# A change to a kernel

A Trainium2 kernel in raw Bass. Each change is traced through the code before it is run; then its result is given, and at the end why.

## The inputs

From the reference program:

~~~python
D_MODEL = 1024
BATCH = 1
SEQ = 1024
DEPTH = 2
D_MIX = D_MODEL
A_WIDTH = D_MIX // 2
A_GROUPS = 8
A_GDIM = A_WIDTH // A_GROUPS
CHUNK = 128
B_HEADS = 8
HEAD_DIM = (D_MIX - A_WIDTH) // B_HEADS
B_WIDTH = B_HEADS * HEAD_DIM
IDX_HEADS = 8
IDX_DIM = HEAD_DIM
TOPK_MAX = 256
Q_BLOCK = 128
ROPE_THETA = 10000.0
LN_EPS = 1e-5
ALPHA = (2.0 * DEPTH) ** 0.25
BETA = (8.0 * DEPTH) ** -0.25
SPLITS = (A_WIDTH, A_WIDTH, A_WIDTH, B_WIDTH, HEAD_DIM, HEAD_DIM, B_WIDTH,
          IDX_HEADS * IDX_DIM, IDX_DIM, IDX_HEADS)
D_IN = sum(SPLITS)
SPLIT_POINTS = tuple(int(p) for p in np.cumsum(SPLITS)[:-1])
DEPTH_2 = 1
GRID_W = 64
PLE_DIM = 256
ATT_HEADS = 8
ATT_KV_HEADS = 2
HEAD_DIM_2 = 128
DN_HEADS = 8
DN_DK = 128
DN_DV = 128
CONV_K = 5
CHUNK_2 = 64
EPS = 1e-6
ATT_W = ATT_HEADS * HEAD_DIM_2
KV_W = ATT_KV_HEADS * HEAD_DIM_2
DN_KW = DN_HEADS * DN_DK
DN_VW = DN_HEADS * DN_DV
_drawn_inputs = setup_inputs
def setup_inputs(seed=0):
    out = dict(first_inputs(seed))
    for name, value in second_inputs(seed + 1).items():
        if name != "x":
            out[name + "_2"] = value
    return out
def setup_inputs(seed=0):
    import zlib
    import numpy as np
    out = dict(_drawn_inputs(seed))
    spreads = {}
    factors = {'v_norm_g': 8.0,
     'v_norm_b': 8.0,
     'b_spatial': 8.0,
     'norm_pre_2': 2.885,
     'q_norm_2': 8.0,
     'k_norm_2': 8.0,
     'dn_norm_2': 21.26,
     'norm_post_2': 13.985,
     'ple_norm_2': 18.176}
    for name, (base, spread) in spreads.items():
        noise = np.random.default_rng([zlib.crc32(name.encode()), seed]).standard_normal(out[name].shape)
        drawn = base * np.exp(spread * noise) if base else spread * noise
        out[name] = __import__('jax').numpy.asarray(drawn.astype(out[name].dtype))
    for name, factor in factors.items():
        out[name] = (out[name] * factor).astype(out[name].dtype)
    return out
~~~

## The kernel

This version passes the check below. Parts that the changes do not touch are left out, as marked.

~~~python
from contextlib import ExitStack
import numpy as np
import concourse.bass as bass
from concourse import mybir
F32 = mybir.dt.float32
F32R = mybir.dt.float32r
I32 = mybir.dt.int32
U32 = mybir.dt.uint32
ALU = mybir.AluOpType
ACT = mybir.ActivationFunctionType
AX = mybir.AxisListType.X
P = 128
SEQ = 1024
D = 1024
NT = SEQ // P
KC = D // P
HALF = 512
DEPTH = 2
A_W = 512
GROUPS = 8
GD = A_W // GROUPS
HEADS = 8
# ... lines 23 to 76 left out
class Core:
    def __init__(self, nc, t, keep):
        self.nc, self.t, self.keep, self.n = nc, t, keep, 0
        self.sems = []
        self.out_stored = [nc.alloc_semaphore(f"out_stored{i}") for i in range(3)]
        self.ps = keep.enter_context(nc.psum_tensor("psum", [P, 8, HALF], F32))
    def sem(self, name):
        self.n += 1
        self.sems.append(self.nc.alloc_semaphore(f"{name}_{self.n}"))
        return self.sems[-1]
# ... lines 87 to 91 left out
    def sb(self, ctx, name, shape, dt=F32, side="left"):
        self.n += 1
        return ctx.enter_context(self.nc.sbuf_tensor(name, shape, dt, side=side))
# ... lines 95 to 163 left out
class FirstTile:
    def __init__(self, k, ctx, l):
# ... lines 166 to 173 left out
        self.power = k.sb(ctx, f"power_first_{l}", [P, 1], side="right")
        (self.s_x, self.s_w, self.s_st, self.s_mv, self.s_pow, self.s_rstd, self.s_xn, self.s_xT, self.s_hf) = (
# ... lines 176 to 184 left out
    def stats(self, dve):
        dve.wait_ge(self.s_x, 16)
        for i in range(2):
            dve.bn_stats(self.st[:, i, :], self.x[:, i * HALF:(i + 1) * HALF]).then_inc(self.s_st, 1)
        dve.wait_ge(self.s_st, 2)
        dve.bn_aggr(self.mv[:, :], self.st[:, :, :]).then_inc(self.s_mv, 1)
    def rstd(self, pool):
        pool.memset(self.power[:, :], -0.5).then_inc(self.s_pow, 1)
        pool.wait_ge(self.s_mv, 1)
        pool.tensor_scalar(self.rs[:, :], self.mv[:, 1:2], LN_EPS, None, ALU.add).then_inc(self.s_pow, 1)
        pool.wait_ge(self.s_pow, 2)
        pool.tensor_tensor(self.rs[:, :], self.rs[:, :], self.power[:, :], ALU.pow).then_inc(self.s_rstd, 1)
# ... lines 197 to 211 left out
class InputsAhead:
    def __init__(self, k, ctx):
# ... lines 214 to 220 left out
        self.power = k.sb(ctx, "fpow_ahead", [P, 1], side="right")
        (self.s_np, self.s_sx, self.s_pow, self.s_rx, self.s_xn, self.s_xT, self.s_hf, self.s_hi, self.s_lo, self.s_st,
# ... lines 223 to 252 left out
    def rstd(self, pool, n):
        if n == 0:
            pool.memset(self.power[:, :], -0.5).then_inc(self.s_pow, 1)
        pool.wait_ge(self.s_sx, n + 1)
        pool.tensor_scalar(self.rs[:, n:n + 1], self.ss[:, n:n + 1], 1.0 / D, EPS, ALU.mult, ALU.add).then_inc(self.s_pow, 1)
        pool.wait_ge(self.s_pow, n + 2)
        pool.tensor_tensor(self.rs[:, n:n + 1], self.rs[:, n:n + 1], self.power[:, :], ALU.pow).then_inc(self.s_rx, 1)
# ... lines 260 to 275 left out
    def split(self, dve):
        dve.wait_ge(self.s_hi, 1)
        dve.tensor_tensor(self.hs0[:, 1], self.hf[:, :].rearrange("p (c q) -> p c q", q=P), self.hs0[:, 0].bitcast(F32),
                          ALU.subtract).then_inc(self.s_lo, 1)
    def store_h(self, sp):
        sp.wait_ge(self.s_hf, 1)
        sp.dma_start(self.k.t["hTd"][:, :, 0:P], self.hf[:, :].rearrange("p (c q) -> p c q", q=P)).then_inc(self.s_st, 16)
def stage_conditioning(k, first):
    nc, t, ps = k.nc, k.t, k.ps
    with ExitStack() as ctx:
# ... lines 286 to 298 left out
        block = ctx.enter_context(nc.Block())
# ... lines 300 to 365 left out
def stage_index_inputs(k, l, x_in, h, first):
    nc, t, ps = k.nc, k.t, k.ps
    XB = 2
    with ExitStack() as ctx:
# ... lines 370 to 377 left out
        power = k.sb(ctx, f"power_{l}", [P, 1])
# ... lines 379 to 388 left out
        s_mm, s_rope, s_rT, s_out, s_ch, s_pow = (k.sem(n) for n in
                                                  ("projected", "roped", "ropedT", "kept", "dve_chain", "pow_chain"))
        s_hf, s_hi, s_lo = k.sem("hT_float"), k.sem("hT_hi"), k.sem("hT_lo")
# ... lines 392 to 398 left out
        block = ctx.enter_context(nc.Block())
# ... lines 400 to 417 left out
        def _(pool):
            pool.memset(power[:, :], -0.5).then_inc(s_pow, 1)
            pool.wait_ge(s_pow, 1)
            cd.clear(pool)
            def split_hT(n):
                pool.wait_ge(s_hi, n + 1)
                tk = slice(n * P, (n + 1) * P)
                pool.tensor_tensor(h.hT[:, 1, :, tk], hf[n % 2], h.hT[:, 0, :, tk].bitcast(F32),
                                   ALU.subtract).then_inc(s_lo, 1)
            for n in range(1, NT):
                pool.wait_ge(s_mv, n)
                pool.tensor_scalar(rstd[:, n:n + 1], mv[:, n, 1:2], LN_EPS, None, ALU.add).then_inc(s_pow, 1)
                pool.wait_ge(s_pow, n + 1)
                pool.tensor_tensor(rstd[:, n:n + 1], rstd[:, n:n + 1], power[:, :], ALU.pow).then_inc(s_rstd, 1)
# ... lines 432 to 434 left out
        def _(pe):
# ... lines 436 to 445 left out
            def project(n):
# ... lines 447 to 462 left out
                mm.then_inc(s_mm, 1)
# ... lines 464 to 481 left out
        def _(act):
            def modulate(n):
                act.wait_ge(s_xT, n)
                if n >= 2:
                    act.wait_ge(s_mm, n - 1)
                    act.wait_ge(s_lo, n - 1)
# ... lines 488 to 513 left out
        def _(dve):
# ... lines 515 to 524 left out
            def rope(n):
                dve.wait_ge(s_mm, n + 1)
# ... lines 527 to 564 left out
                if n:
                    gather(n - 1, 1)
                    rope(n - 1)
                    gather(n - 1, 2)
# ... lines 569 to 575 stand in the diff
    SCORED = NB * HEADS
    CHUNKS = (Q0, V0, ZA0, U0, ZB0)
    OWN = NB - 2
    WIDE = SC_OFF[NB] - SC_OFF[OWN]
# ... lines 580 to 584 left out
    with ExitStack() as ctx:
        ring = h.qs[:, :, :].rearrange("p r (x n) -> p r x n", x=2)
        RING, STAGING, LEAD, TMP = HEADS, 3, 2, 4
        PRE_RING, PRE, PRE_TILES, LAG = 4, KC, NT // 2, 5
        SLICES = len(CHUNKS) * KC
        pre = k.sb(ctx, f"prering_{l}", [P, PRE_RING, 2, HALF], F32R)
        stg = [k.sb(ctx, f"stg{i}_{l}", [P, HALF]) for i in range(STAGING)]
        tmp = [k.sb(ctx, f"ptmp{i}_{l}", [P, HALF]) for i in range(TMP)]
# ... lines 593 to 608 left out
        s_w = [k.sem(f"w_loaded{i}") for i in range(STAGING)]
        s_st = [k.sem(f"stored{i}") for i in range(TMP)]
        s_hi, s_lo, s_used, s_mm, s_ev, s_pre = (k.sem(n) for n in (
            "w_hi", "w_lo", "slice_used", "projected", "evacuated", "early_slice_used"))
# ... lines 613 to 619 stand in the diff
            c, kc = divmod(j, KC)
            if kc < KC - 1:
                eng.wait_ge(s_used, c * (KC - 1) + kc + 1)
            else:
                eng.wait_ge(s_mm, NT * (c + 1))
        def bank(m):
            return ps[:, (m + PRE_TILES) % NT, :]
        @block.sync
        def _(sp):
            w = t["w_in"][l].rearrange("(k p) n -> p k n", p=P)
            for n in range(PRE + SLICES):
                c, kc = place(n)
                if n >= STAGING:
                    sp.wait_ge(s_lo, n - STAGING + 1)
                sp.dma_start(stg[n % STAGING][:, :], w[:, kc, CHUNKS[c]:CHUNKS[c] + HALF]).then_inc(s_w[n % STAGING], 16)
        @block.tensor
        def _(pe):
            def early(q):
                kc, r = divmod(q, 3 * PRE_TILES)
                m, x = divmod(r, 3)
                if r == 0:
                    pe.wait_ge(s_lo, kc + 1)
# ... lines 642 to 645 left out
                if kc == KC - 1:
                    if x == 2:
                        mm.then_inc(s_mm, 1)
                elif r == 3 * PRE_TILES - 1:
                    mm.then_inc(s_pre, 1)
            n = 0
            for i in BLOCKS:
                keys = (i + 1) * P
                for hd in range(HEADS):
# ... lines 655 to 662 left out
                    if n >= LAG:
                        early(2 * (n - LAG))
                        early(2 * (n - LAG) + 1)
                    n += 1
            for q in range(2 * (SCORED - LAG), PRE * 3 * PRE_TILES):
                early(q)
            pe.wait_ge(s_relu, SCORED)
            for j in range(SLICES):
                c, kc = divmod(j, KC)
                pe.wait_ge(s_lo, PRE + j + 1)
                w_hi, w_lo = ring[:, j % RING, 0, :], ring[:, j % RING, 1, :]
                for m in range(0 if c else PRE_TILES, NT):
                    if kc == 0 and c:
                        pe.wait_ge(s_ev, (c - 1) * NT + m + 1)
                    if CHUNKS[c] == ZB0:
# ... lines 678 to 686 left out
                    if kc == KC - 1:
                        mm.then_inc(s_mm, 1)
# ... lines 689 to 691 left out
        def _(act):
            def w_hi(n):
                act.wait_ge(s_w[n % STAGING], 16 * (n // STAGING + 1))
                if n < PRE:
# ... lines 696 to 698 left out
                else:
                    j = n - PRE
# ... lines 701 to 706 left out
            def store(u):
                c, m = divmod(u, NT)
                act.wait_ge(s_ev, u + 1)
                if CHUNKS[c] == ZB0:
# ... lines 711 to 714 left out
                act.dma_start(dst, tmp[u % TMP][:, :]).then_inc(s_st[u % TMP], 16)
            def evacuate(units):
                for u in units:
                    c, m = divmod(u, NT)
                    act.wait_ge(s_mm, u + 1)
                    if u >= TMP:
                        act.wait_ge(s_st[u % TMP], 16 * (u // TMP))
                    act.activation(tmp[u % TMP][:, :], bank(m),
                                   ACT.Silu if CHUNKS[c] in (ZA0, ZB0) else ACT.Copy).then_inc(s_ev, 1)
# ... lines 724 to 731 left out
            for i in BLOCKS:
                keys = (i + 1) * P
                for hd in range(HEADS):
# ... lines 735 to 740 left out
                    if n % (SCORED // PRE) == 1:
                        w_hi(n // (SCORED // PRE))
                    n += 1
            for j in range(SLICES):
                w_hi(PRE + j)
                if j == PRE_TILES - 1:
                    evacuate(range(PRE_TILES))
                if j >= LEAD and (j - LEAD) % KC == KC - 1:
                    c = (j - LEAD) // KC
                    evacuate(range(c * NT if c else PRE_TILES, (c + 1) * NT))
                for r in range(ROUNDS_AT.get(j, 0)):
# ... lines 752 to 759 stand in the diff
            def w_lo(n):
                pool.wait_ge(s_hi, n + 1)
                if n < PRE:
                    dst = pre[:, n % PRE_RING]
                else:
                    dst = ring[:, (n - PRE) % RING]
                pool.tensor_tensor(dst[:, 1, :], stg[n % STAGING][:, :], dst[:, 0, :].bitcast(F32),
                                   ALU.subtract).then_inc(s_lo, 1)
# ... lines 768 to 795 left out
            for n in range(PRE):
                w_lo(n)
            r = 0
            for j in range(SLICES):
                w_lo(PRE + j)
# ... lines 801 to 814 left out
        def _(dve):
# ... lines 816 to 884 left out
            dve.wait_ge(s_rest, 1)
            finish(own)
            dve.wait_ge(s_found, 1)
            dve.tensor_scalar(cand[:, OWN:NB].bitcast(I32), whigh[:, :], -1.0, 32768.0, ALU.mult, ALU.add)
# ... lines 889 to 895 stand in the diff
    TILE = (1, 2, 3, 4, 5, 6, 7, 0)
    VT = NT // 2
    scale = float(HD ** -0.5)
    VALUE_SLOTS = 3
    ROWS = GH // 2 * P
    with ExitStack() as ctx:
# ... lines 902 to 908 left out
        nm = k.sb(ctx, f"nm_{l}", [P, N])
        rs = k.sb(ctx, f"rs_{l}", [P, N])
        ri = k.sb(ctx, f"ri_{l}", [P, N])
        gq = [k.sb(ctx, f"gq{i}_{l}", [P, HALF]) for i in range(2)]
# ... lines 913 to 922 stand in the diff
        st = k.sb(ctx, f"gst_{l}", [P, VT, 6])
        mv = k.sb(ctx, f"gmv_{l}", [P, 2, VT, 2])
        rstd = k.sb(ctx, f"grstd_{l}", [P, 2, VT])
        power = k.sb(ctx, f"gpow_{l}", [P, VT])
# ... lines 927 to 929 left out
        s_in, s_hi, s_lo, s_mv, s_rstd, s_vc, s_vg, s_vn, s_uz, s_wm, s_mix, s_pow = (k.sem(n) for n in (
            "inputs", "q_hi", "q_lo", "mean_var", "rstd", "v_centred", "v_scaled", "v_normed", "u_times_z", "w_masked",
            "mixed", "power"))
# ... lines 933 to 942 stand in the diff
            return n // HEADS + 2 if n % HEADS == 6 and n // HEADS + 2 < NT else None
        def y_after(n):
            i, hd = divmod(n, HEADS)
# ... lines 946 to 961 left out
        def _(sp):
            def load_q(m):
                if m >= 2:
                    sp.wait_ge(s_lo, m - 1)
                sp.dma_start(gq[m % 2][:, :], t["pj"][0, :, TILE[m], :]).then_inc(s_q[m % 2], 16)
            def load_zb(i):
                if i >= 2:
                    sp.wait_ge(s_y, 2 * (i - 1))
                cols = slice(TILE[i] * P, (TILE[i] + 1) * P)
                sp.dma_start(zb[i % 2][:, :, :], t["pj_zbT"][:, :, cols]).then_inc(s_zb[i % 2], 16)
            def load_za(m):
                if m >= 2:
                    sp.wait_ge(s_uz, m - 1)
                sp.dma_start(za[m % 2][:, :], t["pj"][2, :, m, :]).then_inc(s_za[m % 2], 16)
            def load_v(b):
                if b:
                    sp.wait_ge(s_mix, 4 * b)
                sp.dma_start(gv[:, :, :], t["pj"][1, :, VT * b:VT * (b + 1), :]).then_inc(s_v, 16)
            def load_u(b):
                if b:
                    sp.wait_ge(s_T, y_turn(VT * b - 1) + 1)
                sp.dma_start(uz[:, :, :], t["pj"][3, :, VT * b:VT * (b + 1), :]).then_inc(s_u, 16)
            def store_b(i):
                sp.wait_ge(s_y, 2 * (i + 1))
                cols = slice(TILE[i] * P, (TILE[i] + 1) * P)
                sp.dma_start(t["yTd"][:, 4:8, cols], yb[i % 2][:, :, :]).then_inc(s_bst[i % 2], 16)
# ... lines 988 to 1002 stand in the diff
            load_za(1)
# ... lines 1004 to 1010 stand in the diff
                    if i + 1 < NT:
                        load_zb(i + 1)
                if i in (2, 5):
# ... lines 1014 to 1029 left out
        def _(pe):
# ... lines 1031 to 1054 left out
            def turn_q(m):
                pe.wait_ge(s_lo, m + 1)
# ... lines 1057 to 1083 left out
            def values(v, slot):
# ... lines 1085 to 1087 left out
                    pe.wait_ge(s_pT, turn_at[GH * v + 3] + len(parts(v // 2)))
                for kb in range(slot * (i + 1) // VALUE_SLOTS, (slot + 1) * (i + 1) // VALUE_SLOTS):
                    for b in range(2):
                        mm = pe.matmul(ps[HD * b:HD * (b + 1), 6, 0:ROWS], h.val[:, kb, b, :], pT[v % 2][:, kb, b, :, :],
# ... lines 1092 to 1102 stand in the diff
                if n + AHEAD < N:
                    scores(n + AHEAD)
                if values_after(n) is not None:
                    values(*values_after(n))
# ... lines 1107 to 1116 left out
        def _(act):
# ... lines 1118 to 1151 left out
            for n in range(N):
                if n + AHEAD - 1 < N:
                    exps(n + AHEAD - 1)
                keep_probs(n)
                if q_after(n) is not None:
                    keep_q(q_after(n))
                if y_after(n) is not None:
# ... lines 1159 to 1165 stand in the diff
                                   sq[m % 2][:, :, 0, :], ALU.subtract).then_inc(s_lo, 1)
            def variance(b):
                pool.wait_ge(s_mv, b + 1)
                pool.tensor_scalar(rstd[:, b, :], mv[:, b, :, 1], LN_EPS, None, ALU.add).then_inc(s_pow, 1)
                pool.wait_ge(s_pow, b + 2)
                pool.tensor_tensor(rstd[:, b, :], rstd[:, b, :], power[:, :], ALU.pow).then_inc(s_rstd, 1)
            def scale_v(m):
                pool.wait_ge(s_vc, m + 1)
                pool.tensor_tensor(gv[:, m % VT, :], gv[:, m % VT, :], vg[:, 0, :], ALU.mult).then_inc(s_vg, 1)
                pool.wait_ge(s_vg, m + 1)
# ... lines 1176 to 1181 stand in the diff
            for i in range(NT):
                if i + 2 < NT:
                    low(i + 2)
# ... lines 1185 to 1190 left out
        def _(dve):
# ... lines 1192 to 1245 left out
            def v_stats(b, j):
                dve.wait_ge(s_v, 16 * (b + 1))
# ... lines 1248 to 1256 left out
            def times_z(b, j):
                m = VT * b + j
                dve.wait_ge(s_u, 16 * (b + 1))
                dve.wait_ge(s_za[m % 2], 16 * (m // 2 + 1))
                dve.tensor_tensor(uz[:, j, :], uz[:, j, :], za[m % 2][:, :], ALU.mult).then_inc(s_uz, 1)
            rope_products(0)
# ... lines 1263 to 1274 stand in the diff
                    mask(n + AHEAD)
                if n % GH == GH - 1:
                    invert(n // GH)
                if n >= 2 * GH and n % GH == 0:
# ... lines 1279 to 1293 left out
def stage_first_output(k, l, x_in, x_out, first, ahead):
    nc, t, ps = k.nc, k.t, k.ps
    with ExitStack() as ctx:
# ... lines 1297 to 1299 left out
        LEAD, SLOTS = 3, 4
# ... lines 1301 to 1314 left out
        power = k.sb(ctx, f"opow_{l}", [P, 1])
        s_gb, s_mm, s_g, s_mv, s_rstd, s_pow, s_o, s_ch = (k.sem(n) for n in (
            "gb_loaded", "projected", "gated", "mean_var", "rstd", "pool_chain", "done",
            "dve_chain"))
        s_x = [k.sem(f"x_loaded{i}") for i in range(2)]
        s_st = [k.sem(f"x_stored{i}") for i in range(3)]
        block = ctx.enter_context(nc.Block())
        @block.sync
        def _(sp):
# ... lines 1324 to 1341 left out
            for n in range(NT + 1):
# ... lines 1343 to 1350 left out
                if n:
                    sp.wait_ge(s_o, n)
                    sp.dma_start(x_out[(n - 1) * P:n * P, :], zb[(n - 1) % 3][:, :]).then_inc(s_st[(n - 1) % 3], 16)
                if first and n == 3:
                    sp.wait_ge(s_st[0], 16)
                    first.load_x(sp, x_out)
                    first.load_w(sp)
                if ahead and n == 3:
                    sp.wait_ge(s_st[0], 16)
# ... lines 1360 to 1364 left out
                if ahead and n == 4:
                    sp.wait_ge(s_st[1], 16)
# ... lines 1367 to 1370 left out
            for i in range(3):
                sp.wait_ge(s_st[i], 16 * len(range(i, NT, 3)))
            if ahead:
                sp.wait_ge(ahead.s_st, 16)
        @block.tensor
        def _(pe):
            def part(n, kc):
# ... lines 1378 to 1382 left out
                if kc == KC - 1:
                    mm.then_inc(s_mm, 1)
# ... lines 1385 to 1403 left out
        def _(act):
            def y_hi(n):
                act.wait_ge(s_yl[n % YF], 16 * (n // YF + 1))
                if n >= YS:
                    act.wait_ge(s_mm, n - YS + 1)
# ... lines 1409 to 1428 left out
        def _(pool):
            pool.memset(power[:, :], -0.5).then_inc(s_pow, 1)
# ... lines 1431 to 1436 left out
            for n in range(NT):
# ... lines 1438 to 1440 left out
                pool.tensor_scalar(rstd[:, n:n + 1], mv[:, n, 1:2], LN_EPS, None, ALU.add).then_inc(s_pow, 1)
                pool.wait_ge(s_pow, n + 2)
                pool.tensor_tensor(rstd[:, n:n + 1], rstd[:, n:n + 1], power[:, :], ALU.pow).then_inc(s_rstd, 1)
# ... lines 1444 to 1451 left out
        def _(dve):
# ... lines 1453 to 1457 left out
            for n in range(NT + 1):
# ... lines 1459 to 1464 left out
                if n < NT:
                    z = zb[n % 3]
                    if n >= 3:
                        dve.wait_ge(s_st[n % 3], 16 * (n // 3))
                    dve.wait_ge(s_mm, n + 1)
# ... lines 1470 to 1488 left out
def stage_attention_inputs(k, a, ahead):
    nc, t, ps = k.nc, k.t, k.ps
    NH = HALF // D2
    CH = 3
# ... lines 1493 to 1496 left out
    SLICES, STAGING = CH * KC, 4
    with ExitStack() as ctx:
# ... lines 1499 to 1516 left out
        power = k.sb(ctx, "fpow", [P, NH])
        (s_in, s_sx, s_rx, s_xn, s_xT, s_hf, s_hi, s_lo, s_whi, s_wlo, s_mm, s_sq, s_v, s_sum, s_rh, s_cd, s_rp, s_rT,
         s_kept, s_ch, s_pow) = (k.sem(n) for n in (
# ... lines 1520 to 1524 left out
        s_st = [k.sem(f"h_stored{i}") for i in range(2)]
        block = ctx.enter_context(nc.Block())
# ... lines 1527 to 1533 left out
        def _(sp):
# ... lines 1535 to 1546 left out
            def store_h(n):
                sp.wait_ge(s_hf, n)
                sp.dma_start(t["hTd"][:, :, n * P:(n + 1) * P], hf[n % 2][:, :, :]).then_inc(s_st[n % 2], 16)
# ... lines 1550 to 1554 left out
            sp.dma_start(wn[:, 0, :], t["q_norm_2"].to_broadcast([P, D2])).then_inc(s_in, 16)
            sp.dma_start(wn[:, 1, :], t["k_norm_2"].to_broadcast([P, D2])).then_inc(s_in, 16)
            sp.dma_start(rope[:, :, :, :], t["c_rope"]).then_inc(s_in, 16)
            store_h(1)
            for v in range(KC + STAGING, SLICES):
# ... lines 1560 to 1566 left out
            for i in range(2):
                sp.wait_ge(s_st[i], 16 * len(range(1, NT)[(i + 1) % 2::2]))
        @block.gpsimd
        def _(pool):
            pool.memset(power[:, :], -0.5).then_inc(s_pow, 1)
            pool.wait_ge(s_pow, 1)
            done = [1]
            def rsqrt(dst, src, size, pw, sem):
                pool.tensor_scalar(dst, src, 1.0 / size, EPS, ALU.mult, ALU.add).then_inc(s_pow, 1)
                done[0] += 1
                pool.wait_ge(s_pow, done[0])
                pool.tensor_tensor(dst, dst, pw, ALU.pow).then_inc(sem, 1)
            def rstd_x(n):
                pool.wait_ge(s_sx, n - 1)
                rsqrt(rx[:, n:n + 1], ssx[:, n:n + 1], D, power[:, 0:1], s_rx)
            def rstd_heads(u):
                pool.wait_ge(s_sum, u + 1)
                rsqrt(rh[:, u, :], ssh[:, u, :], D2, power[:, :], s_rh)
# ... lines 1585 to 1590 left out
            for v in range(KC, SLICES):
# ... lines 1592 to 1606 left out
        def _(pe):
# ... lines 1608 to 1618 left out
            for u, (n, c) in enumerate(UNITS):
                if n:
                    pe.wait_ge(s_lo, n)
# ... lines 1622 to 1629 left out
                mm.then_inc(s_mm, 1)
# ... lines 1631 to 1639 left out
        def _(act):
# ... lines 1641 to 1646 left out
            def scale_h(n):
                act.wait_ge(s_xT, n)
                if n >= 3:
                    act.wait_ge(s_lo, n - 2)
                    act.wait_ge(s_st[n % 2], 16 * ((n - 1) // 2))
# ... lines 1652 to 1660 left out
            def squares(u):
                n, c = UNITS[u]
                act.wait_ge(s_mm, u + 1)
# ... lines 1664 to 1666 left out
                if c == 0:
                    act.activation(a.v[:, n, :], ps[:, 2 + u % 3, KVH * D2:], ACT.Copy).then_inc(s_v, 1)
            def keep_turned(n):
                act.wait_ge(s_rT, n + 1)
                if n == NT - 2:
                    act.wait_ge(s_wlo, SLICES - KC)
# ... lines 1673 to 1704 left out
        def _(dve):
# ... lines 1706 to 1709 left out
            def split_h(n):
                dve.wait_ge(s_hf, n)
                if n >= 2:
                    dve.wait_ge(s_mm, last(n - 2) + 1)
                dve.tensor_copy(hs[n % 2][:, 0], hf[n % 2][:, :, :]).then_inc(s_hi, 1)
                dve.wait_ge(s_hi, n)
                dve.tensor_tensor(hs[n % 2][:, 1], hf[n % 2][:, :, :], hs[n % 2][:, 0].bitcast(F32),
                                  ALU.subtract).then_inc(s_lo, 1)
# ... lines 1718 to 1727 left out
            dve.wait_ge(s_in, 48)
            for u, (n, c) in enumerate(UNITS):
# ... lines 1730 to 1743 left out
                if c == 0:
                    dve.wait_ge(s_v, kv_units(u))
# ... lines 1746 to 1764 left out
def stage_dense_attention(k, a, branch):
# ... lines 1766 to 1770 left out
    with ExitStack() as ctx:
# ... lines 1772 to 1781 left out
        s_qk, s_nm, s_exp, s_ri, s_row, s_rk, s_T, s_pT, s_lo, s_pv, s_o, s_ch = (k.sem(n) for n in (
# ... lines 1783 to 1788 left out
        block = ctx.enter_context(nc.Block())
# ... lines 1790 to 1798 left out
        def _(pe):
# ... lines 1800 to 1813 left out
            def turn(n):
                pe.wait_ge(s_exp, n + 1)
                for c in range(2):
                    u = 2 * n + c
                    if u >= 2:
                        pe.wait_ge(s_lo, u - 1)
# ... lines 1820 to 1832 left out
            def values(m, piece):
                if piece == 0:
                    pe.wait_ge(s_lo, 2 * G * (m + 1))
# ... lines 1836 to 1923 left out
        def _(dve):
# ... lines 1925 to 1933 left out
            def keep_low(n):
                for c in range(2):
                    dve.wait_ge(s_pT, 2 * n + c + 1)
                    dst = pT[n // G % 2][:, :, 4 * c:4 * c + 4, n % G, :]
                    dve.tensor_tensor(dst[:, 1], ps[:, 4 + c, :].rearrange("p (b q) -> p b q", b=4),
                                      dst[:, 0].bitcast(F32), ALU.subtract).then_inc(s_lo, 1)
# ... lines 1940 to 1971 left out
class MixAhead:
    TILES = 3
# ... lines 1974 to 1977 left out
def stage_branch(k, yT, w_branch, gate_off, silu_off, mix_out, y_in=None, mix_in=None, ahead=None, conv=None, first=None):
# ... lines 1979 to 1982 left out
    RING, STAGING, LEAD, TMP, U = 4, 3, 2, 3, 8
    SLICES = len(kinds) * KC
    DONE = 1 if first else 0
    with ExitStack() as ctx:
# ... lines 1987 to 1995 left out
        s_hi, s_lo, s_hhi, s_hlo, s_yhi, s_ylo = (k.sem(n) for n in ("w_hi", "w_lo", "hT_hi", "hT_lo", "y_hi", "y_lo"))
        s_used, s_mm, s_act, s_sm, s_in, s_mul, s_add, s_st = (k.sem(n) for n in (
            "slice_used", "projected", "activated", "silu_used", "mix_loaded", "multiplied", "mixed", "stored"))
        s_chi, s_clo = k.sem("conv_hi_ahead"), k.sem("conv_lo_ahead")
        block = ctx.enter_context(nc.Block())
        def loads(n, ring):
            return 16 * (n // ring + 1 - (1 if first and n % ring == 0 else 0))
        def wait_slice(eng, n):
# ... lines 2004 to 2006 left out
            else:
                eng.wait_ge(s_mm, U * (c + 1))
        @block.sync
        def _(sp):
            win = t["w_in_2"][0].rearrange("(k p) n -> p k n", p=P)
            wbr = w_branch[0].rearrange("(k p) n -> p k n", p=P)
            for n in range(DONE, SLICES):
# ... lines 2014 to 2019 left out
                if n >= STAGING + DONE:
                    sp.wait_ge(s_lo, n - STAGING + 1 - DONE)
# ... lines 2022 to 2034 left out
                if mix_in is not None and c == GATED and kc == KC - 1:
                    sp.wait_ge(s_ylo, KC)
                    sp.dma_start(yT[:, :, :], mix_in).then_inc(s_in, 16)
            if ahead:
                for half in range(2):
                    n = SLICES + half
                    sp.wait_ge(s_lo, n - STAGING + 1)
# ... lines 2042 to 2044 left out
            for f in range(KC):
                sp.wait_ge(s_add, 2 * f + 2)
                sp.dma_start(mix_out[:, f, kept:], mixT[:, f, kept:]).then_inc(s_st, 16)
            sp.wait_ge(s_st, 16 * KC)
        @block.tensor
        def _(pe):
            for n in range(SLICES):
# ... lines 2052 to 2056 left out
                if n >= DONE:
                    pe.wait_ge(s_lo, n + 1 - DONE)
                w = ring[:, n % RING] if n >= DONE else first.w[:, :, :]
                w_hi, w_lo = w[:, 0, :], w[:, 1, :]
                for m in range(U):
# ... lines 2062 to 2071 left out
                    if kc == KC - 1:
                        mm.then_inc(s_mm, 1)
# ... lines 2074 to 2076 left out
        def _(act):
            def activate(c):
                what, part = kinds[c]
                for m in range(U):
                    u = c * U + m
                    f, half = divmod(m, 2)
                    act.wait_ge(s_mm, u + 1)
                    if what == "silu":
                        if u >= TMP:
                            act.wait_ge(s_sm, u - TMP + 1)
                        act.activation(tmp[u % TMP][:, :], ps[:, m, :], ACT.Silu).then_inc(s_act, 1)
# ... lines 2088 to 2110 left out
        def _(pool):
            for n in range(DONE, SLICES):
# ... lines 2113 to 2122 left out
                pool.tensor_tensor(ring[:, n % RING, 1, :], stg[n % STAGING][:, :], ring[:, n % RING, 0, :].bitcast(F32),
                                   ALU.subtract).then_inc(s_lo, 1)
            if ahead:
                for half in range(2):
# ... lines 2127 to 2129 left out
                    pool.tensor_tensor(ahead.w0[:, 1, at], stg[n % STAGING][:, :], ahead.w0[:, 0, at].bitcast(F32),
                                       ALU.subtract).then_inc(s_lo, 1)
        @block.vector
        def _(dve):
# ... lines 2134 to 2138 left out
            for u in range(2 * U):
# ... lines 2140 to 2144 left out
                dve.tensor_tensor(dst, dst, tmp[u % TMP][:, :], ALU.mult).then_inc(s_sm, 1)
# ... lines 2146 to 2155 left out
            for u in range(2 * U):
# ... lines 2157 to 2168 left out
                dve.wait_ge(s_mm, GATED * U + u + 1)
# ... lines 2170 to 2174 left out
                else:
                    dve.tensor_tensor(dst, ps[:, u % U, :], dst, ALU.mult).then_inc(s_mul, 1)
                    dve.wait_ge(s_mul, u + 1)
                    dve.wait_ge(s_in, 16)
# ... lines 2179 to 2230 left out
def stage_conv(k, hg, hs, d, sc, ahead):
# ... lines 2232 to 2234 left out
    with ExitStack() as ctx:
        decays = hg == 0
        BASE = 2 if ahead else 0
        CHUNKS = list(range(1, KC)) if ahead else list(range(KC))
# ... lines 2239 to 2242 left out
        ws = [k.sb(ctx, f"cws{i}_{hg}", [P, 2, KC, D2], F32R) for i in range(2)]
# ... lines 2244 to 2269 left out
        power = k.sb(ctx, f"cpow_{hg}", [P, NT])
# ... lines 2271 to 2279 left out
        block = ctx.enter_context(nc.Block())
        @block.sync
        def _(sp):
# ... lines 2283 to 2304 left out
            for i, kc in enumerate(CHUNKS):
                if not ahead and kc == 1:
                    load_w(1)
                if i >= STAGING:
                    sp.wait_ge(s_hlo[CHUNKS[i - STAGING] % 2], low_count(CHUNKS[i - STAGING]))
# ... lines 2310 to 2314 left out
                if kc == 3:
                    sp.dma_start(taps5[:, :, :], t["conv_w_2"][0].rearrange("c (x n) -> c x n", x=3)
                                 [:, :, hg * HG * D2:(hg + 1) * HG * D2]).then_inc(s_in, 16)
# ... lines 2318 to 2336 left out
        def _(pe):
            ident = k.cst[:, C_ID:C_ID + P]
            def part(u, kc):
# ... lines 2340 to 2348 left out
                if kc == KC - 1:
                    mm.then_inc(s_mm, 1)
# ... lines 2351 to 2456 left out
        def _(act):
# ... lines 2458 to 2467 left out
            def evacuate(c):
                if c >= 2:
                    act.wait_ge(s_cv, c - 1)
                for half in range(2):
                    u = 2 * c + half
                    act.wait_ge(s_mm, u + 1)
# ... lines 2474 to 2558 left out
        def _(pool):
            pool.memset(power[:, :], -0.5).then_inc(s_pc, 1)
# ... lines 2561 to 2579 left out
            for c in range(1, C + 1):
# ... lines 2581 to 2586 left out
                if 0 <= h < HG:
# ... lines 2588 to 2590 left out
                    pool.tensor_tensor(rk[:, h, :], rk[:, h, :], power[:, :], ALU.pow).then_inc(s_rk, 1)
# ... lines 2592 to 2697 left out
def stage_delta(k, hg, d, sc):
# ... lines 2699 to 2701 left out
    with ExitStack() as ctx:
# ... lines 2703 to 2725 left out
        power = k.sb(ctx, f"dpow_{hg}", [P, 2, HG])
# ... lines 2727 to 2739 left out
        block = ctx.enter_context(nc.Block())
# ... lines 2741 to 3299 left out
def stage_mix_out(k, x3, wg, kept):
    nc, t, ps = k.nc, k.t, k.ps
    THREE = ((0, 0), (0, 1), (1, 0))
    LEAD, SLOTS, STAGING, SLICES = kept.TILES, 4, 3, 2 * KC
    FIRST = 2
    with ExitStack() as ctx:
# ... lines 3306 to 3313 left out
        power = k.sb(ctx, "mpow", [P, 1])
        s_np, s_mhi, s_mlo, s_whi, s_wlo, s_mm, s_ss, s_rs, s_y, s_x3, s_pc = (k.sem(n) for n in (
# ... lines 3316 to 3320 left out
        block = ctx.enter_context(nc.Block())
        def slice_of(v):
            dst, v = (w, v - FIRST) if v < SLICES else (wg, v - SLICES)
# ... lines 3324 to 3326 left out
        def _(sp):
# ... lines 3328 to 3331 left out
            def load_w(v):
                name = "w_out_2" if v < SLICES else "w_ple_gate_2"
                kc, half = divmod(v % SLICES, 2)
# ... lines 3335 to 3341 left out
            for v in range(FIRST, SLICES):
                load_w(v)
                if v == SLICES // 2:
                    load_mix(LEAD)
            sp.dma_start(np_[:, :], t["norm_post_2"].to_broadcast([P, D])).then_inc(s_np, 16)
            for n in range(2, NT):
# ... lines 3348 to 3350 left out
                if n >= 5:
                    for v in range(SLICES + 4 * (n - 5), SLICES + 4 * (n - 4)):
# ... lines 3353 to 3355 left out
            for v in range(2 * SLICES - 4, 2 * SLICES):
                load_w(v)
        @block.tensor
        def _(pe):
            def part(n, kc, half):
# ... lines 3361 to 3365 left out
                if half == 1 and kc == KC - 1:
                    mm.then_inc(s_mm, 1)
# ... lines 3368 to 3373 left out
            pe.wait_ge(s_wlo, SLICES - FIRST)
# ... lines 3375 to 3385 left out
        def _(act):
            def mix_hi(n):
                act.wait_ge(s_mix, 16 * (n - LEAD + 1))
                act.wait_ge(s_mm, n - LEAD + 1)
# ... lines 3390 to 3394 left out
            def square(n):
                act.wait_ge(s_mm, n + 1)
# ... lines 3397 to 3400 left out
            for v in range(FIRST, SLICES):
                w_hi(v)
            for n in range(NT):
# ... lines 3404 to 3406 left out
                if 2 <= n < 6:
                    for v in range(SLICES + 4 * (n - 2), SLICES + 4 * (n - 1)):
                        w_hi(v)
        @block.gpsimd
        def _(pool):
            pool.memset(power[:, :], -0.5).then_inc(s_pc, 1)
# ... lines 3413 to 3416 left out
            for v in range(FIRST, SLICES):
                w_lo(v)
            for n in range(NT):
# ... lines 3420 to 3422 left out
                pool.tensor_tensor(rs[:, n:n + 1], rs[:, n:n + 1], power[:, :], ALU.pow).then_inc(s_rs, 1)
                if 2 <= n < 6:
                    for v in range(SLICES + 4 * (n - 2), SLICES + 4 * (n - 1)):
# ... lines 3426 to 3443 left out
def stage_ple(k, x3, wg):
# ... lines 3445 to 3447 left out
    with ExitStack() as ctx:
# ... lines 3449 to 3458 left out
        power = k.sb(ctx, "ppow", [P, 1])
# ... lines 3460 to 3463 left out
        s_st = k.out_stored
        block = ctx.enter_context(nc.Block())
# ... lines 3466 to 3468 left out
        def _(sp):
# ... lines 3470 to 3472 left out
            for n in range(NT):
                sp.wait_ge(s_o, n + 1)
                sp.dma_start(t["out"][0, n * P:(n + 1) * P, :], m[n % 3][:, :]).then_inc(s_st[n % 3], 16)
            for i in range(3):
                sp.wait_ge(s_st[i], 16 * len(range(i, NT, 3)))
# ... lines 3478 to 3548 left out
        def _(pool):
            pool.memset(power[:, :], -0.5).then_inc(s_pc, 1)
            pool.wait_ge(s_whi, 1)
            pool.tensor_tensor(wp[:, 1], wst[:, :, :], wp[:, 0].bitcast(F32), ALU.subtract).then_inc(s_wlo, 1)
            for n in range(NT):
# ... lines 3554 to 3556 left out
                pool.tensor_tensor(rs[:, n:n + 1], rs[:, n:n + 1], power[:, :], ALU.pow).then_inc(s_rs, 1)
        @block.vector
        def _(dve):
# ... lines 3560 to 3574 left out
            for n in range(NT + 1):
                if n < NT:
                    dve.wait_ge(s_sg, n + 1)
                    dve.wait_ge(s_e, n + 1)
                    if n >= 3:
                        dve.wait_ge(s_st[n % 3], 16 * (n // 3))
# ... lines 3581 to 3590 left out
class Store:
    pass
def build(nc, t):
    keep = ExitStack()
    with keep:
# ... lines 3596 to 3599 left out
        with ExitStack() as first:
# ... lines 3601 to 3605 left out
            early = ExitStack()
            tile0 = FirstTile(k, early, 0)
            stage_conditioning(k, tile0)
            for l in range(DEPTH):
                x_in = t["x"][0] if l == 0 else t["x1"]
# ... lines 3611 to 3623 stand in the diff
                else:
                    tile0, inputs = None, InputsAhead(k, early)
                stage_first_output(k, l, x_in, t["x1"] if l == 0 else t["x2"], tile0, inputs)
            k.recycle_semaphores()
        second_block(k, inputs, early)
def second_block(k, inputs, early):
    t = k.t
    with ExitStack() as att:
        a = Store()
        with ExitStack() as qkv:
# ... lines 3634 to 3638 left out
            early.close()
# ... lines 3640 to 3645 left out
    mixing = ExitStack()
    with ExitStack() as delta:
        d = Store()
# ... lines 3649 to 3654 left out
        with ExitStack() as heads:
# ... lines 3656 to 3660 left out
            for hg in range(DH // HG):
                with ExitStack() as early:
                    sc = Scan(k, early, hg)
                    with ExitStack() as conv:
                        hs = k.sb(conv, f"hTs_{hg}", [P, 2, KC, SEQ], F32R)
                        stage_conv(k, hg, hs, d, sc, conv_ahead if hg == 0 else None)
                    with ExitStack() as scan:
# ... lines 3668 to 3673 left out
    with ExitStack() as out:
# ... lines 3675 to 3677 left out
        mixing.close()
        stage_ple(k, x3, wg)
_INS = ["x", "c", "positions", "w_ada", "b_ada", "w_in", "v_norm_g", "v_norm_b", "w_spatial", "b_spatial",
# ... lines 3681 to 3703 left out
~~~

## The check

Each version is built for the chip and then run in the instruction-level simulator with its race detector on. The run must end, and the outputs must be finite and agree with the reference within bounds. A version can fail by a data race, a semaphore race, a deadlock, NaN or inf, wrong values, a read of memory that it has not written, or a refusal by the build. The simulator fills memory that was never written with NaN and refuses most reads of bytes that still belong to an earlier tile. The race detector takes semaphore waits and drains, with what follows from them, as order. Queue order serves between TensorE's matmuls and transposes, except in the row-tile case below; on another engine it does not order a compute instruction's write after an earlier compute instruction's read, whatever the distance. It also counts as data races, when nothing orders them, two engines on one PSUM bank and 32-partition quadrant, reads included; two matmuls from different row tiles of one tiling mode into one bank and quadrant; and two Pool instructions in which different Q7 cores both read or both write the same 16 partitions, the cores being counted from each operand's start partition. A wait on an engine's compute instruction covers its earlier compute instructions. Most reads of SBUF or PSUM bytes last written under another tensor's name are refused, padding included.

## Change 1, to the kernel above

~~~diff
--- before.py
+++ after.py
@@ -569,7 +569,7 @@
             for x in range(3):
                 gather(NT - 1, x)
             rope(NT - 1)
-def stage_select(k, l, h):
+def stage_select(k, l, h, block):
     nc, t, ps = k.nc, k.t, k.ps
     BLOCKS = range(FREE_BLOCKS, NT)
     NB = len(BLOCKS)
@@ -613,7 +613,6 @@
         s_key, s_rest, s_found, s_pc = (k.sem(n) for n in ("keys_ready", "low_used", "wide_found", "pool_chain"))
         s_bias = [k.sem(f"wide_bias{b}") for b in range(2)]
         s_cnt = [k.sem(f"wide_counted{b}") for b in range(2)]
-        block = ctx.enter_context(nc.Block())
         def place(n):
             return (0, n) if n < PRE else divmod(n - PRE, KC)
         def wait_slice(eng, j):
@@ -752,8 +751,6 @@
                     count_wide(FIRST_ROUND[j] + r)
             evacuate(range((len(CHUNKS) - 1) * NT, len(CHUNKS) * NT))
             store(len(CHUNKS) * NT - 1)
-            for i in range(TMP):
-                act.wait_ge(s_st[i], 16 * (len(CHUNKS) * NT // TMP))
         @block.gpsimd
         def _(pool):
             link = chainer(pool, s_pc)
@@ -889,7 +886,12 @@
             link(dve.tensor_scalar(kept[:, OWN:NB].bitcast(I32), wlow[:, :], -1.0, 0.5, ALU.mult, ALU.add))
             link(dve.tensor_tensor(cur[:, OWN:NB], cand[:, OWN:NB], kept[:, OWN:NB], ALU.bitwise_or))
             finish(range(OWN, NB))
-def stage_attend(k, l, h):
+        done = Store()
+        done.s_mm, done.early, done.all = s_mm, PRE_TILES, NT * len(CHUNKS)
+        done.s_lo, done.slices = s_lo, PRE + SLICES
+        done.s_ev, done.s_st, done.TMP = s_ev, s_st, TMP
+    return done
+def stage_attend(k, l, h, block, done):
     nc, t, ps = k.nc, k.t, k.ps
     N = NT * HEADS
     PM, AHEAD, GH = 5, 4, 4
@@ -913,10 +915,10 @@
         sq = [k.sb(ctx, f"gsq{i}_{l}", [P, HEADS, 2, HD]) for i in range(2)]
         cosq = k.sb(ctx, f"gcos_{l}", [P, HEADS, 2, HD // 2])
         sinq = k.sb(ctx, f"gsin_{l}", [P, HEADS, 2, HD // 2])
+        za = [k.sb(ctx, f"gza{i}_{l}", [P, HALF]) for i in range(2)]
+        ws = k.sb(ctx, f"ws_{l}", [P, GROUPS, P])
         gv = k.sb(ctx, f"gv_{l}", [P, VT, HALF])
         uz = k.sb(ctx, f"guz_{l}", [P, VT, HALF])
-        za = [k.sb(ctx, f"gza{i}_{l}", [P, HALF]) for i in range(2)]
-        ws = k.sb(ctx, f"ws_{l}", [P, GROUPS, P])
         wmT = k.sb(ctx, f"wmT_{l}", [P, GROUPS, P])
         bs = k.sb(ctx, f"bs_{l}", [P, GROUPS])
         vg = k.sb(ctx, f"vg_{l}", [P, 2, A_W])
@@ -933,10 +935,9 @@
         s_q = [k.sem(f"q_loaded{i}") for i in range(2)]
         s_zb = [k.sem(f"zb_loaded{i}") for i in range(2)]
         s_za = [k.sem(f"za_loaded{i}") for i in range(2)]
-        s_v, s_u = k.sem("v_loaded"), k.sem("u_loaded")
+        s_v, s_u, s_ws = k.sem("v_loaded"), k.sem("u_loaded"), k.sem("w_spatial_loaded")
         s_bst = [k.sem(f"y_b_stored{i}") for i in range(2)]
         s_ast = [k.sem(f"y_a_stored{i}") for i in range(2)]
-        block = ctx.enter_context(nc.Block())
         def parts(p):
             return [range(a, min(a + 4, TILE[p] + 1)) for a in range(0, TILE[p] + 1, 4)]
         def q_after(n):
@@ -988,15 +989,23 @@
             def store_a(m):
                 sp.wait_ge(s_pT, y_turn(m) + 1)
                 sp.dma_start(t["yTd"][:, 0:4, m * P:(m + 1) * P], ya[m % VT][:, :, :]).then_inc(s_ast[m % 2], 16)
+            sp.wait_ge(done.s_mm, done.early)
+            for i in range(done.TMP):
+                sp.wait_ge(done.s_st[i], 16 * (NT // done.TMP))
             load_q(0)
             load_q(1)
-            sp.dma_start(ws[:, :, :], t["w_spatial"][l].rearrange("g t s -> t g s")).then_inc(s_in, 16)
+            sp.wait_ge(done.s_lo, done.slices)
+            sp.dma_start(ws[:, :, :], t["w_spatial"][l].rearrange("g t s -> t g s")).then_inc(s_ws, 16)
+            load_q(2)
+            sp.wait_ge(done.s_mm, done.all)
+            for i in range(done.TMP):
+                sp.wait_ge(done.s_st[i], 16 * (done.all // done.TMP))
+            load_zb(0)
+            load_zb(1)
             sp.dma_start(bs[:, :], t["b_spatial"][l].rearrange("g t -> t g"),
                          allow_slow_non_contiguous=True).then_inc(s_in, 16)
             sp.dma_start(vg[:, 0, :], t["v_norm_g"][l:l + 1, :].to_broadcast([P, A_W])).then_inc(s_in, 16)
             sp.dma_start(vg[:, 1, :], t["v_norm_b"][l:l + 1, :].to_broadcast([P, A_W])).then_inc(s_in, 16)
-            load_zb(0)
-            load_zb(1)
             load_v(0)
             load_u(0)
             load_za(0)
@@ -1004,7 +1013,7 @@
             for i in range(NT):
                 if i == 4:
                     load_v(1)
-                if i + 2 < NT:
+                if i and i + 2 < NT:
                     load_q(i + 2)
                 if i:
                     store_b(i - 1)
@@ -1092,11 +1101,13 @@
                                        start=(kb == 0), stop=(kb == i))
                     if kb == i:
                         mm.then_inc(s_pv, 1)
+            pe.wait_ge(done.s_ev, done.all - NT + 2)
             turn_q(0)
-            pe.wait_ge(s_in, 64)
+            pe.wait_ge(s_ws, 16)
             for q in range(2):
                 turn(2 + q, [ws[:, g, :] for g in range(4 * q, 4 * q + 4)])
             turn_q(1)
+            pe.wait_ge(done.s_ev, done.all)
             for n in range(AHEAD):
                 scores(n)
             for n in range(N):
@@ -1159,7 +1170,6 @@
                     keep_y(y_after(n))
         @block.gpsimd
         def _(pool):
-            pool.memset(power[:, :], -0.5).then_inc(s_pow, 1)
             def low(m):
                 pool.wait_ge(s_hi, m + 1)
                 pool.tensor_tensor(sq[m % 2][:, :, 1, :].bitcast(F32R), gq[m % 2][:, :].rearrange("p (h d) -> p h d", h=HEADS),
@@ -1176,6 +1186,7 @@
                 pool.tensor_tensor(gv[:, m % VT, :], gv[:, m % VT, :], vg[:, 1, :], ALU.add).then_inc(s_vn, 1)
             low(0)
             low(1)
+            pool.memset(power[:, :], -0.5).then_inc(s_pow, 1)
             pool.wait_ge(s_pT, 4)
             pool.tensor_tensor(wmT[:, :, :], wmT[:, :, :], bc(k.cst[:, C_TRIF:C_TRIF + P], 1, GROUPS),
                                ALU.mult).then_inc(s_wm, 1)
@@ -1263,12 +1274,13 @@
             rope_sum(0)
             rope_products(1)
             rope_sum(1)
+            dve.wait_ge(done.s_mm, done.all)
             dve.memset(free_bias[:, :], 0.0)
             link(dve.engine_nop())
             link(dve.tensor_copy(free_bias[:, (FREE_BLOCKS - 1) * P:], k.cst[:, C_CAUS:C_CAUS + P]))
             for n in range(AHEAD):
                 mask(n)
-            dve.wait_ge(s_in, 64)
+            dve.wait_ge(s_in, 48)
             for n in range(N):
                 i, hd = divmod(n, HEADS)
                 if n + AHEAD < N:
@@ -3611,13 +3623,16 @@
                 k.layer = l
                 with ExitStack() as layer:
                     h = Layer(k, layer)
+                    joined = ExitStack()
                     with ExitStack() as projecting:
                         h.hT = k.sb(projecting, f"hT_{l}", [P, 2, KC, SEQ], F32R)
                         h.kis = k.sb(projecting, f"kis_{l}", [P, 2, SEQ], F32R)
                         stage_index_inputs(k, l, x_in, h, tile0)
                         early.close()
-                        stage_select(k, l, h)
-                    stage_attend(k, l, h)
+                        block = joined.enter_context(k.nc.Block())
+                        done = stage_select(k, l, h, block)
+                    stage_attend(k, l, h, block, done)
+                    joined.close()
                 k.recycle_semaphores()
                 if l + 1 < DEPTH:
                     tile0, inputs = FirstTile(k, early, l + 1), None
~~~

### Trace

1. The diff, hunk by hunk.
- Signature: `stage_select` takes `block`.
- Select no longer opens its own `nc.Block()`.
- ScalarE's closing waits on `s_st[i]` are removed.
- `done` exports `s_mm`, `s_lo`, `s_ev`, `s_st`, with early = 4, all = 40, slices = 48, TMP = 4. `stage_attend` takes `block, done`.
- `za` and `ws` are now allocated before `gv` and `uz`.
- New semaphore `s_ws`; attend's own Block is removed.
- SP: waits on `done.s_mm`, `done.s_st`, `done.s_lo`; `ws` moves to `s_ws`; `load_q(2)` and `load_zb(0..1)` move.
- The SP loop skips `load_q(2)` at i = 0.
- PE: waits `s_ev >= 34`, `s_ws >= 16`, `s_ev >= 40`.
- Pool: the `power` memset moves after `low(1)`.
- DVE: waits `s_mm >= 40` before the `free_bias` memset; `s_in` 64 becomes 48.
- `build`: one Block spans both stages; `projecting` (`hT`, `kis`) closes while it is open.

2. What goes with the removed boundary: each engine now runs its select code and then its attend code with no barrier. Attend's left-side buffers are allocated over `hT`, `kis` and select's freed buffers. Sizes per partition: `hT` 2·8·1024·4 = 64 KiB, `kis` 8 KiB, `pre` 4·2·512·4 = 16 KiB, `stg` 6 KiB, `tmp` 8 KiB. Counted from the shared base, `hT` takes 0–64, `kis` 64–72, `pre` 72–88, `stg` 88–94, `tmp` 94–102 KiB, if nothing is allocated before `pre` and allocation is stack-like. Attend's first allocations (lines 902–908) are left out, so the offsets of `gq`, `sq`, `za`, `ws` cannot be formed.

3. Are the new counts reachable? `early` increments `s_mm` at kc = 7, x = 2 for m = 0..3, giving 4. Chunk 0 adds m = 4..7, giving 8; four more chunks give 40. `s_ev` counts units 0..39, giving 40. `s_lo`: 8 + 40 = 48. `s_st[i]`: units with u % 4 = i number 10, so 160 = `16 * (done.all // done.TMP)`. The attend `s_in` now takes `bs` and two `vg` loads, 48, matching DVE's wait. All agree.

4. Can two DMAs meet `s_st[i] >= 32`? Store u+4 follows `evacuate`'s `act.wait_ge(s_st[u % TMP], 16 * (u // TMP))`. For slot 0, store 8 issues only after ScalarE saw `s_st[0] >= 32`. One DMA is in flight per semaphore, so value 32 means stores i and i+4 have landed.

5. `load_q(0)`, `load_q(1)` read `pj[0]` tiles 1 and 2, written by stores 1 and 2. The waits at 32 on all four `s_st` cover units 0..7, the whole Q chunk; `load_q(2)` (tile 3) is covered too. `load_zb`, `load_v`, `load_u`, `load_za` follow the waits at 160, which cover all 40 stores and replace the removed ScalarE waits.

6. Does the `gq` destination overwrite something live? These loads issue while PE still runs later chunks over `hT`. `s_mm >= 4` covers PE up to the last `early` matmul, so all score matmuls and all reads of `pre`. It was incremented before the main `hT` loop, so `gq` is safe only over `kis` or `pre`. With `gq` 2·2 KiB, `sq` 2·(8·2·64·4) = 8 KiB, `cosq`+`sinq` 4 KiB, the group is 16 KiB, the size of `pre`. The earlier writers of `pre` are covered through PE's `pe.wait_ge(s_lo, kc + 1)`. The exact start depends on the omitted lines.

7. `ws` (8·128·4 = 4 KiB) loads after `s_lo >= 48`. That closes Pool's reads of `stg`, and ScalarE's through `pool.wait_ge(s_hi, n + 1)`. After the 16 KiB group come `za` 4 KiB and `ws` 4 KiB: 8 KiB against 6 KiB of `stg`. If `gq` began exactly at `pre`, `ws` would span 92–96 and reach `tmp[0]`, whose last evacuation (u = 36) is not ordered by `s_lo >= 48`. If `gq` begins 2 to 8 KiB lower, inside `kis`, `ws` falls in `pre` or `stg`, both covered. The printed lines do not fix the start; a race here is possible, not shown.

8. Deadlock on SP? `load_q(2)` waits attend `s_lo >= 1`, from Pool's `low(0)`, which waits `s_hi >= 1`. Its producer runs in attend code, probably `rope_products(0)` or `rope_sum(0)` on DVE after DVE's select code ends. That select code needs `s_rest`, `s_found`, from Pool, which ScalarE feeds, and none of these needs SP past `load_q(1)`: SP issued all 48 weight slices before. `sp.wait_ge(done.s_lo, 48)` needs only select work. No cycle forms among the printed waits.

9. PSUM. `bank(m)` is (m+4) % 8. `s_ev >= 34` covers units 32 and 33, banks 4 and 5. `turn_q(0)` and `turn_q(1)` follow; their bank is in omitted lines. `turn(2 + q, ...)` also precedes `s_ev >= 40`. If its first argument were a bank, banks 2 and 3 hold units 38, 39. The later `pool.wait_ge(s_pT, 4)` before using `wmT` fits turns numbered 0..3, so 2+q reads as a turn index. There is also transitive order: `turn_q(0)` waits attend `s_lo >= 1`, which follows DVE's end of select, which follows `s_found`; whether that reaches the last `evacuate` is not printed. `scores` come after `s_ev >= 40`, which frees all eight banks.

10. Pool's memset of `power` (attend, 16 bytes). It now follows `low(1)`, hence `s_hi >= 2`, so DVE's select work is covered. In `variance(b)`: memset gives 1, `tensor_scalar` at b = 0 gives 2 = `b + 2`; at b = 1, 3. The memset precedes both in Pool's stream and the wait covers it. What it overlays is not printed; Pool's own select reads were followed by waits in the chain only as far as the omitted lines show.

11. DVE's `free_bias` memset is allocated among the first attend buffers, so probably over `hT`. `dve.wait_ge(done.s_mm, done.all)` covers PE's last `hT` read. ScalarE's attend writes follow its last `evacuate`, which waited `s_mm >= 40`. DVE's rope writes before that wait go to the `sq`, `gq`, `cosq` group; DVE saw `s_q`, which carries SP's `s_mm >= 4`.

12. PE formerly waited `s_in >= 64`, now only `s_ws`. `bs` and `vg` are read after DVE's wait at 48; Pool's `scale_v` inherits that through `s_vc`. One extra semaphore and no extra SBUF; `recycle_semaphores` still follows `joined.close()`.

13. Weighing. All counts balance and no wait cycle appears. No fault is certain from the printed lines. The possible faults are all data races over reused memory: `ws` reaching `tmp` (step 7), `gq` placement (step 6), banks used before `s_ev >= 40` (step 9). The riskiest new access is the `ws` load, closed by `sp.wait_ge(done.s_lo, done.slices)` when it lies within `pre` or `stg`. The forecast is a pass, with a data race the likeliest alternative.

Verdict before the run: it passes the check (chance of passing: 62 in 100).

### Result

The version passed the check. It also gave the right result on a Trainium2 chip.

## Why change 1 passed

A near version failed with a semaphore race:

~~~text
SemaphoreRace: SP (I-4256) increments semaphore 188:inputs_198 from 16 to 32 and is not ordered after PE (I-4350)'s wait for it >= 16, which can be met by SP (I-4246) (incremented it to 16) and also by this update: on hardware the wait may pass after either.
~~~

From that version to this one:

~~~diff
--- before.py
+++ after.py
@@ -936,5 +936,5 @@
         s_zb = [k.sem(f"zb_loaded{i}") for i in range(2)]
         s_za = [k.sem(f"za_loaded{i}") for i in range(2)]
-        s_v, s_u = k.sem("v_loaded"), k.sem("u_loaded")
+        s_v, s_u, s_ws = k.sem("v_loaded"), k.sem("u_loaded"), k.sem("w_spatial_loaded")
         s_bst = [k.sem(f"y_b_stored{i}") for i in range(2)]
         s_ast = [k.sem(f"y_a_stored{i}") for i in range(2)]
@@ -996,5 +996,5 @@
             load_q(1)
             sp.wait_ge(done.s_lo, done.slices)
-            sp.dma_start(ws[:, :, :], t["w_spatial"][l].rearrange("g t s -> t g s")).then_inc(s_in, 16)
+            sp.dma_start(ws[:, :, :], t["w_spatial"][l].rearrange("g t s -> t g s")).then_inc(s_ws, 16)
             load_q(2)
             sp.wait_ge(done.s_mm, done.all)
@@ -1104,5 +1104,5 @@
             pe.wait_ge(done.s_ev, done.all - NT + 2)
             turn_q(0)
-            pe.wait_ge(s_in, 16)
+            pe.wait_ge(s_ws, 16)
             for q in range(2):
                 turn(2 + q, [ws[:, g, :] for g in range(4 * q, 4 * q + 4)])
@@ -1281,5 +1281,5 @@
             for n in range(AHEAD):
                 mask(n)
-            dve.wait_ge(s_in, 64)
+            dve.wait_ge(s_in, 48)
             for n in range(N):
                 i, hd = divmod(n, HEADS)
~~~

The fragile place is PE's read of `ws` in `turn(2 + q, ...)`. PE now needs this one load early, while the `bs` and two `vg` loads issue later, after `sp.wait_ge(done.s_mm, done.all)`. The pair `.then_inc(s_ws, 16)` and `pe.wait_ge(s_ws, 16)` keeps it right: among the printed lines only that DMA increments `s_ws`, so 16 means `ws` has landed.

The near version put `ws` on `s_in` and waited `pe.wait_ge(s_in, 16)`. The message names `inputs_198`: PE's wait (I-4350) can be met by I-4246, the `ws` load, or by I-4256, the `bs` load, which takes it from 16 to 32: these are the first two loads on `s_in` in SP's code, and the waits and loads printed between them put them ten instructions apart, as the numbers are. SP's waits on `done.s_mm` and `done.s_st` cover select work and order that load neither after PE's wait nor after the `ws` load's increment.

The rule behind the message: where DMAs increment one semaphore, a DMA increment that a `>=` wait does not count must be ordered after the wait or after the increments that the wait counts. The Trainium skill ("DMA: Bandwidth & Descriptors") agrees: with two DMAs in flight on one semaphore, the later one's engine completions can fill the count before the earlier has landed, which was seen as stale reads on trn2.

Before the change, `ws` also shared `s_in`, protected by the wait for the full 64 = 4·16. Now three loads remain, and `dve.wait_ge(s_in, 48)` is again the full count.

The trace in hindsight. The forecast was right. Steps 3 to 5 carried it: 40, 48, 160 and 48 recount correctly, and the `s_st` waits replace ScalarE's removed ones. The trace never asked why `s_ws` exists: step 12 notes it without testing a partial wait on `s_in`, the near version's fault. Steps 2, 6, 7, 10 and 11 rested on left-out allocations, step 8 on a guessed `s_hi` producer, step 9 on a guessed meaning of `2 + q`. The pass settles, for the checker, the suspected races on `ws` over `tmp`, `gq` placement and early PSUM banks: none was reported. The actual offsets remain unprinted.

To carry over. When a change lets a consumer wait early for one of several DMAs that share a semaphore, check that every increment the wait does not count is ordered after the wait or after the increments it counts, or that the load has a semaphore of its own; then recount the remaining waits on the shared one.
